# A change to a kernel

A Trainium2 kernel in raw Bass. Each change is traced through the code before it is run; then its result is given, and at the end why.

## The inputs

From the reference program:

~~~python
D_MODEL = 1024
BATCH = 1
SEQ = 512
DEPTH = 2
MEM_LEN = 256
RMS_EPS = 1e-6
POOL_GROUPS = 4
POOL_GROUP_W = D_MODEL // 16
POOL_W = POOL_GROUPS * POOL_GROUP_W
POOL_WINDOWS = (2, 4, 8, 16)
MOBA_HEADS = 4
MOBA_HD = D_MODEL // 16
MOBA_W = MOBA_HEADS * MOBA_HD
MOBA_BLOCK = 256
MOBA_TOPK = 3
MOBA_Q_CHUNK = 16
ROPE_THETA = 500000.0
ROPE_DIMS = MOBA_HD // 4
DN_HEADS = 8
DN_HD = D_MODEL // 16
DN_W = DN_HEADS * DN_HD
DN_CONV = 4
DN_CHUNK = 64
N_BRANCH = 3
OFF_POOL = 0
OFF_MOBA = OFF_POOL + POOL_W
OFF_DN_QKV = OFF_MOBA + 3 * MOBA_W
OFF_DN_BETA = OFF_DN_QKV + 3 * DN_W
OFF_DN_ALPHA = OFF_DN_BETA + DN_HEADS
OFF_DN_Z = OFF_DN_ALPHA + DN_HEADS
OFF_GATE = OFF_DN_Z + DN_W
IN_COLS = OFF_GATE + N_BRANCH * D_MODEL
XA_HEADS = 4
XA_HD = D_MODEL // 8
XA_W = XA_HEADS * XA_HD
DENSE_FF = 2816
N_EXPERTS = 8
MOE_TOPK = 2
EXPERT_FF = DENSE_FF // 2
N_DENSE = (DEPTH + 1) // 2
N_MOE = DEPTH // 2
kernel_name = "hybrid_pool_moba_gdn_moe_block"
~~~

The reference program's inputs, by name, type and shape:

~~~text
x: float32 [1, 512, 1024]
mem: float32 [1, 256, 1024]
positions: int32 [1, 512]
mix_norm_g: float32 [2, 1024]
w_in: float32 [2, 1024, 6160]
pool_w: float32 [2, 4, 64, 64]
pool_scale: float32 [2, 256]
dn_conv_w: float32 [2, 4, 1536]
dn_a_log: float32 [2, 8]
dn_dt_bias: float32 [2, 8]
dn_norm_g: float32 [2, 64]
w_up_pool: float32 [2, 256, 1024]
w_up_moba: float32 [2, 256, 1024]
w_up_dn: float32 [2, 512, 1024]
w_out: float32 [2, 1024, 1024]
xa_norm_g: float32 [2, 1024]
mem_norm_g: float32 [2, 1024]
xa_wq: float32 [2, 1024, 512]
xa_wkv: float32 [2, 1024, 1024]
xa_wo: float32 [2, 512, 1024]
ffn_norm_g: float32 [2, 1024]
dense_w_gate_up: float32 [1, 1024, 5632]
dense_w_down: float32 [1, 2816, 1024]
moe_router: float32 [1, 1024, 8]
moe_w_gate_up: float32 [1, 8, 1024, 2816]
moe_w_down: float32 [1, 8, 1408, 1024]
final_norm_g: float32 [1024]
~~~

## The kernel

This version passes the check below. Parts that the changes do not touch are left out, as marked.

~~~python
from contextlib import ExitStack
import numpy as np
import concourse.bass as bass
from concourse import mybir
F32 = mybir.dt.float32
F32R = mybir.dt.float32r
I32 = mybir.dt.int32
ALU = mybir.AluOpType
ACT = mybir.ActivationFunctionType
AX = mybir.AxisListType
P = 128
SEQ = 512
D = 1024
DEPTH = 2
MEM = 256
KT = D // P
TT = SEQ // P
RMS_EPS = 1e-6
POOL_WINDOWS = (2, 4, 8, 16)
HD = 64
PAIRS = 4
CH = 64
NC = SEQ // CH
MOBA_PAIRS = 2
XH = 4
FF = 1408
FT = FF // P
NE = 8
DENSE_PARTS = 2
UNIT = KT * P
BIG = FT * P
MIX_UNITS = 2 + 2 + MOBA_PAIRS * 2 + PAIRS * 4 + KT * 4 + KT + 4 + XH * 2 + KT // 2
LEVELS = 6
ROPE_HALF = 8
ROPE_THETA = 500000.0
NEG = -1e30
MAGIC = 12582912.0
V_MIXG, V_XAG, V_MEMG, V_FFNG, V_FING = 0, 8, 16, 24, 32
V_CONV = 40
V_POOLS = 88
V_DNG = 90
V_ALOG = 91
V_DTB = 95
V_DENSE = 99
NV = 100
C_ID, C_ONE, C_BONE, C_ROT, C_UB, C_VB = 0, 128, 256, 384, 512, 640
C_V64, C_U64, C_LOW, C_UPI, C_ID64, C_LV1 = 768, 832, 896, 960, 1024, 1088
C_LVT = 1152
C_CAUS = C_LVT + LEVELS * 64
C_CNT = C_CAUS + SEQ
C_FREQ = C_CNT + 2 * SEQ
C_RANK = C_FREQ + 1
C_EPS = C_RANK + NE
NCST = C_EPS + 1
def constants():
    c = np.zeros((P, NCST), np.float32)
    p = np.arange(P)[:, None]
    j = np.arange(P)[None, :]
    same = (p // HD) == (j // HD)
    c[:, C_ID:C_ID + P] = p == j
    c[:, C_ONE:C_ONE + P] = 1
    c[:, C_BONE:C_BONE + P] = same
    jd = j % HD
    c[:, C_ROT:C_ROT + P] = (1.0 * ((p == j - ROPE_HALF) & (jd >= ROPE_HALF) & (jd < 2 * ROPE_HALF))
                             - 1.0 * ((p == j + ROPE_HALF) & (jd < ROPE_HALF)))
    c[:, C_UB:C_UB + P] = same & (p <= j)
    c[:, C_VB:C_VB + P] = same & (p > j)
    r = p % CH
    k = np.arange(CH)[None, :]
    c[:, C_V64:C_V64 + CH] = r > k
    c[:, C_U64:C_U64 + CH] = r <= k
    c[:, C_LOW:C_LOW + CH] = r > k
    c[:, C_UPI:C_UPI + CH] = k >= r
    c[:, C_ID64:C_ID64 + CH] = r == k
    for l in range(LEVELS):
        s = 1 << l
        low = (r // (2 * s) == k // (2 * s)) & (r % (2 * s) >= s) & (k % (2 * s) < s)
        up = (r // (2 * s) == k // (2 * s)) & (k % (2 * s) >= s) & (r % (2 * s) < s)
        if l == 0:
            c[:, C_LV1:C_LV1 + CH] = low
        c[:, C_LVT + l * CH:C_LVT + (l + 1) * CH] = up
    t = np.arange(SEQ)[None, :]
    c[:, C_CAUS:C_CAUS + SEQ] = np.where(t - (SEQ - P) <= p, 0.0, NEG)
    for b in range(2):
        w = np.where(p < HD, POOL_WINDOWS[2 * b], POOL_WINDOWS[2 * b + 1])
        c[:, C_CNT + b * SEQ:C_CNT + (b + 1) * SEQ] = 1.0 / np.minimum(t + 1, w)
    freq = np.power(np.float32(ROPE_THETA), -np.arange(ROPE_HALF, dtype=np.float32) * np.float32(2.0) / np.float32(16))
    d = np.arange(P) % HD
    c[:, C_FREQ] = np.where(d < 2 * ROPE_HALF, freq[d % ROPE_HALF], 0.0)
    c[:, C_RANK:C_RANK + NE] = NE - np.arange(NE)[None, :]
    c[:, C_EPS] = RMS_EPS
    return c
def program(nc, x_t, mem_t, pos, cst, vec, wsm, wst, wdn, out_t):
    ctx = ExitStack()
    with ctx:
        def sb(name, shape, dt=F32):
            return ctx.enter_context(nc.sbuf_tensor(name, shape, dt))
        def sem(name):
            return ctx.enter_context(nc.semaphore(name))
        X = sb("X", [P, KT, SEQ])
        h_hi = sb("h_hi", [P, KT, SEQ], F32R)
        h_lo = sb("h_lo", [P, KT, SEQ], F32R)
        C = sb("C", [P, NCST])
        vecs = sb("vecs", [P, NV])
        NSM = 2 * P + KT * 16 + KT * NE
        wsmall = sb("wsmall", [P, NSM])
        raw = sb("raw", [P, 2, BIG])
        w_hi = sb("w_hi", [P, 2, BIG], F32R)
        w_lo = sb("w_lo", [P, 2, BIG], F32R)
        ropeC = sb("ropeC", [P, SEQ])
        ropeS = sb("ropeS", [P, SEQ])
        rinv = sb("rinv", [P, SEQ])
        tA = sb("tA", [P, SEQ])
        tB = sb("tB", [P, SEQ])
        tC = sb("tC", [P, SEQ])
        tD = sb("tD", [P, SEQ])
        tE = sb("tE", [P, SEQ])
        B_hi = sb("B_hi", [P, FT, SEQ], F32R)
        B_lo = sb("B_lo", [P, FT, SEQ], F32R)
        AR_COLS = 11500
        with ExitStack() as same:
            def first(name, shape, dt):
                return same.enter_context(nc.sbuf_tensor(name, shape, dt))
            M_hi = first("M_hi", [P, KT, SEQ], F32R)
            M_lo = first("M_lo", [P, KT, SEQ], F32R)
        with ExitStack() as same:
            N_hi = first("N_hi", [P, KT, MEM], F32R)
            N_lo = first("N_lo", [P, KT, MEM], F32R)
        AR = sb("AR", [P, AR_COLS])
        at = [0]
        def arena(*shape):
            n = int(np.prod(shape))
            a = AR[:, at[0]:at[0] + n]
            at[0] += n
            assert at[0] <= AR_COLS, at[0]
            if len(shape) == 2:
                return a.rearrange("p (a b) -> p a b", a=shape[0])
            if len(shape) == 3:
                return a.rearrange("p (a b c) -> p a b c", a=shape[0], b=shape[1])
            return a
        ps = ctx.enter_context(nc.psum_tensor("ps", [P, 8, SEQ], F32))
        ident = C[:, C_ID:C_ID + P]
        id64 = C[:, C_ID64:C_ID64 + CH]
        at[0] = 0
# ... lines 145 to 152 left out
        at[0] = 0
        px = [arena(16 + SEQ) for _ in range(2)]
        pw = [arena(16 + SEQ) for _ in range(2)]
        at[0] = 0
# ... lines 157 to 165 left out
        end_cv, at[0] = at[0], at_cv
        XX, MT, P1 = (arena(NC, CH) for _ in range(3))
        at[0] = end_cv
# ... lines 169 to 172 left out
        St = arena(CH)
        vn = arena(CH)
        ost = arena(NC)
        at[0] = 0
        cg = arena(NE, SEQ)
        lg, oh1, oh2, tt1, comb = (arena(TT, NE) for _ in range(5))
        m1, m2, m3 = (arena(TT) for _ in range(3))
        cb = arena(TT, P)
        gu = arena(SEQ)
        at[0] = 2 * KT * MEM
        xv = arena(2, XH * P)
        xvh = arena(2, P)
# ... lines 185 to 190 left out
        at[0] = 0
# ... lines 192 to 199 left out
        raw_full = [sem(f"raw_full{s}") for s in range(2)]
        raw_free = [sem(f"raw_free{s}") for s in range(2)]
        hi_full = [sem(f"hi_full{s}") for s in range(2)]
        split_full = [sem(f"split_full{s}") for s in range(2)]
        split_free = [sem(f"split_free{s}") for s in range(2)]
        pool_own = sem("pool_own")
        act_own = sem("act_own")
        dve_own = sem("dve_own")
        acc_free = [sem(f"acc_free{s}") for s in range(2)]
        to_act = sem("to_act")
        to_dve = sem("to_dve")
        act_pe = sem("act_pe")
        dve_pe = sem("dve_pe")
        act_dve = sem("act_dve")
        dve_act = sem("dve_act")
        dve_sp = sem("dve_sp")
        store_out = sem("store_out")
        block = ctx.enter_context(nc.Block())
        @block.sync
        def _(sp):
            sp.dma_start(C[:, :], cst).then_inc(load_cst, 16)
            sp.dma_start(tA[:, :].bitcast(I32), pos.to_broadcast([P, SEQ])).then_inc(load_pos, 16)
            sp.dma_start(X[:, :, :], x_t).then_inc(load_x, 16)
            for s in range(2):
                sp.sem_inc(raw_free[s], 1)
            with sp.Fori(0, DEPTH) as lay:
                sp.wait_ge(dve_sp, 1).then_inc(dve_sp, -1)
                sp.dma_start(vecs[:, :], vec[bass.ds(lay, 1)].rearrange("a p n -> (a p) n")).then_inc(load_vec, 16)
                sp.dma_start(wsmall[:, :], wsm[bass.ds(lay, 1)].rearrange("a p n -> (a p) n")).then_inc(load_sm, 16)
                with sp.Fori(0, MIX_UNITS // 2) as i:
                    for s in range(2):
                        sp.wait_ge(raw_free[s], 1).then_inc(raw_free[s], -1)
                        sp.dma_start(raw[:, s, 0:UNIT],
                                     wst[bass.ds(lay * (MIX_UNITS + DENSE_PARTS * 2 * FT) + i * 2 + s, 1)]
                                     .rearrange("a p n -> (a p) n")).then_inc(raw_full[s], 16)
                with sp.Fori(0, lay * (NE - DENSE_PARTS) + DENSE_PARTS) as e:
                    with sp.Fori(0, FT) as i:
                        for s in range(2):
                            sp.wait_ge(raw_free[s], 1).then_inc(raw_free[s], -1)
                            sp.dma_start(raw[:, s, 0:UNIT],
                                         wst[bass.ds(lay * (MIX_UNITS + DENSE_PARTS * 2 * FT) + MIX_UNITS
                                                     + e * (2 * FT) + i * 2 + s, 1)]
                                         .rearrange("a p n -> (a p) n")).then_inc(raw_full[s], 16)
                    with sp.Fori(0, KT // 2) as i:
                        for s in range(2):
                            sp.wait_ge(raw_free[s], 1).then_inc(raw_free[s], -1)
                            sp.dma_start(raw[:, s, :],
                                         wdn[bass.ds(lay * (DENSE_PARTS * KT) + e * KT + i * 2 + s, 1)]
                                         .rearrange("a p n -> (a p) n")).then_inc(raw_full[s], 16)
            for s in range(2):
                sp.wait_ge(raw_free[s], 1).then_inc(raw_free[s], -1)
                sp.dma_start(raw[:, s, 0:UNIT], wst[0:1].rearrange("a p n -> (a p) n")).then_inc(raw_full[s], 16)
            sp.wait_ge(dve_sp, 1).then_inc(dve_sp, -1)
            sp.wait_ge(dve_sp, 1).then_inc(dve_sp, -1)
            sp.dma_start(out_t, final).then_inc(store_out, 16)
            sp.wait_ge(store_out, 16)
        @block.gpsimd
        def _(pool):
            def rest(s, n):
                pool.wait_ge(hi_full[s], 1).then_inc(hi_full[s], -1)
                nc.gpsimd.tensor_tensor(w_lo[:, s, 0:n], raw[:, s, 0:n], w_hi[:, s, 0:n].bitcast(F32),
                                        ALU.subtract).then_inc(pool_own, 1)
                pool.wait_ge(pool_own, 1).then_inc(pool_own, -1)
                pool.sem_inc(raw_free[s], 1)
                pool.sem_inc(split_full[s], 1)
            with pool.Fori(0, DEPTH) as lay:
                with pool.Fori(0, MIX_UNITS // 2):
                    for s in range(2):
                        rest(s, UNIT)
                with pool.Fori(0, lay * (NE - DENSE_PARTS) + DENSE_PARTS):
                    with pool.Fori(0, FT):
                        for s in range(2):
                            rest(s, UNIT)
                    with pool.Fori(0, KT // 2):
                        for s in range(2):
                            rest(s, BIG)
        @block.tensor
        def _(pe):
            mm = nc.tensor.matmul
            def prod3(acc, whi, wlo, xhi, xlo, start, stop):
                mm(acc, wlo, xhi, start=start, stop=False)
                mm(acc, whi, xlo, start=False, stop=False)
                return mm(acc, whi, xhi, start=False, stop=stop)
            def unit(s, hi, lo, n=SEQ, nk=KT):
                pe.wait_ge(split_full[s], 1).then_inc(split_full[s], -1)
                pe.wait_ge(acc_free[s], 1).then_inc(acc_free[s], -1)
                for k in range(nk):
                    last = prod3(ps[:, s, 0:n], w_hi[:, s, k * P:(k + 1) * P], w_lo[:, s, k * P:(k + 1) * P],
                                 hi[:, k, 0:n], lo[:, k, 0:n], k == 0, k == nk - 1)
                return last
            def sumsq(n=SEQ):
                for k in range(KT):
                    pe.wait_ge(act_pe, 1).then_inc(act_pe, -1)
                    mm(ps[:, 2, 0:n], C[:, C_ONE:C_ONE + P], (tA, tE)[k % 2][:, 0:n],
                       start=(k == 0), stop=(k == KT - 1)).then_inc(to_act, 1)
            def both(o, a, b, n):
                for h in range(2):
# ... lines 297 to 304 left out
            with pe.Fori(0, DEPTH) as lay:
# ... lines 306 to 366 left out
                with pe.Fori(0, PAIRS):
# ... lines 368 to 377 left out
                    Q, K, V = (qkv[:, i, :] for i in range(3))
# ... lines 379 to 469 left out
                        last.then_inc(to_dve, 1)
                sumsq()
                pe.wait_ge(dve_pe, 1).then_inc(dve_pe, -1)
                for t in range(TT):
                    for k in range(KT):
                        c = 2 * P + KT * 16 + k * NE
                        for part in (h_lo, h_hi):
                            last = mm(ps[:, 4 + t, 0:NE], part[:, k, t * P:(t + 1) * P].bitcast(F32), wsmall[:, c:c + NE],
                                      start=(k == 0 and part is h_lo), stop=(k == KT - 1 and part is h_hi))
                last.then_inc(to_dve, 1)
                with pe.Fori(0, NE):
                    pe.wait_ge(dve_pe, 1).then_inc(dve_pe, -1)
                    for t in range(TT):
                        last = mm(ps[:, 3, t * P:(t + 1) * P], cb[:, t, :], ident, start=True, stop=True)
                    last.then_inc(to_dve, 1)
                pe.wait_ge(dve_pe, 1).then_inc(dve_pe, -1)
                with pe.Fori(0, lay * (NE - DENSE_PARTS) + DENSE_PARTS):
                    with pe.Fori(0, FT):
                        unit(0, h_hi, h_lo).then_inc(to_act, 1)
                        unit(1, h_hi, h_lo).then_inc(to_dve, 1)
                    pe.wait_ge(dve_pe, 1).then_inc(dve_pe, -1)
                    with pe.Fori(0, KT // 2):
                        for s in range(2):
                            unit(s, B_hi, B_lo, nk=FT).then_inc(to_dve, 1)
            sumsq()
        @block.scalar
        def _(act):
            def fn(out, in_, f, *posts, **kw):
                nc.scalar.activation(out, in_, f, **kw).then_inc(act_own, 1)
                act.wait_ge(act_own, 1).then_inc(act_own, -1)
                for p in posts:
                    act.sem_inc(p, 1)
            def rsqrt(out, in_, scale, *posts):
                fn(out, in_, ACT.Ln, scale=scale, bias=C[0:out.shape[0], C_EPS:C_EPS + 1])
                fn(out, out, ACT.Exp, *posts, scale=-0.5)
            def norm(src, n=SEQ):
                for k in range(KT):
                    if k >= 2:
                        act.wait_ge(to_act, 1).then_inc(to_act, -1)
                    fn((tA, tE)[k % 2][:, 0:n], src[:, k, 0:n], ACT.Square, act_pe)
                for _ in range(2):
                    act.wait_ge(to_act, 1).then_inc(to_act, -1)
                rsqrt(rinv[:, 0:n], ps[:, 2, 0:n], 1.0 / D, act_dve)
            def high(s, n=UNIT):
                act.wait_ge(raw_full[s], 16).then_inc(raw_full[s], -16)
                act.wait_ge(split_free[s], 1).then_inc(split_free[s], -1)
                nc.scalar.activation(w_hi[:, s, 0:n], raw[:, s, 0:n], ACT.Copy).then_inc(hi_full[s], 1)
# ... lines 517 to 525 left out
            with act.Fori(0, DEPTH) as lay:
# ... lines 527 to 557 left out
                with act.Fori(0, PAIRS):
# ... lines 559 to 574 left out
                    for l in range(1, LEVELS):
                        act.wait_ge(to_act, 1).then_inc(to_act, -1)
                        fn(P1.rearrange("p a b -> p (a b)"), ps[:, 2, :], ACT.Copy, act_pe)
                    act.wait_ge(to_act, 1).then_inc(to_act, -1)
                    fn(Uu.rearrange("p a b -> p (a b)"), ps[:, 2, :], ACT.Copy)
                    fn(wT.rearrange("p a b -> p (a b)"), ps[:, 3, :], ACT.Copy, act_pe)
                    act.wait_ge(dve_act, 1).then_inc(dve_act, -1)
                    rsqrt(ost, ost, 1.0 / HD, act_dve)
                with act.Fori(0, KT):
                    act.wait_ge(dve_act, 1).then_inc(dve_act, -1)
                    for b, s in enumerate((0, 1, 0)):
                        act.wait_ge(to_act, 1).then_inc(to_act, -1)
                        act.sem_inc(split_free[s], 1)
                        fn(gts[b][:, :], ps[:, s, :], ACT.Sigmoid, acc_free[s], act_dve)
# ... lines 589 to 618 left out
                norm(X)
                act.wait_ge(dve_act, 1).then_inc(dve_act, -1)
                fn(m3, m3, ACT.Exp, act_dve)
                with act.Fori(0, lay * (NE - DENSE_PARTS) + DENSE_PARTS):
                    def hidden(n):
                        act.wait_ge(to_act, 1).then_inc(to_act, -1)
                        act.sem_inc(split_free[0], 1)
                        act.wait_ge(dve_act, 1).then_inc(dve_act, -1)
                        fn(gu, ps[:, 0, :], ACT.Silu, acc_free[0], act_dve)
                        for s in range(2):
                            high(s, n)
                    with act.Fori(0, FT - 1):
                        hidden(UNIT)
                    hidden(BIG)
                    with act.Fori(0, KT // 2 - 1):
                        for s in range(2):
                            high(s, BIG)
                    for s in range(2):
                        high(s, UNIT)
                act.wait_ge(dve_act, 1).then_inc(dve_act, -1)
            act.wait_ge(dve_act, 1).then_inc(dve_act, -1)
            norm(X)
        @block.vector
        def _(dve):
            V = nc.vector
            def v(ins, *posts):
                ins.then_inc(dve_own, 1)
                dve.wait_ge(dve_own, 1).then_inc(dve_own, -1)
                for p in posts:
                    dve.sem_inc(p, 1)
            def parts(src, hi, lo, *posts):
                v(V.tensor_copy(hi, src))
                v(V.tensor_tensor(lo, src, hi.bitcast(F32), ALU.subtract), *posts)
            def tile_of(t, i):
                return t[:, bass.ds(i, 1), :].rearrange("p a n -> p (a n)")
            def norm(src, g, hi, lo, n=SEQ):
                dve.wait_ge(act_dve, 1).then_inc(act_dve, -1)
                for k in range(KT):
                    tmp = (tB, tC)[k % 2][:, 0:n]
                    v(V.scalar_tensor_tensor(out=tmp, in0=src[:, k, 0:n], scalar=vecs[:, g + k:g + k + 1],
                                             in1=rinv[:, 0:n], op0=ALU.mult, op1=ALU.mult))
                    parts(tmp, hi[:, k, 0:n], lo[:, k, 0:n])
                dve.sem_inc(dve_pe, 1)
# ... lines 662 to 685 left out
            with dve.Fori(0, DEPTH) as lay:
# ... lines 687 to 859 left out
                            x = tile_of(X, i * 4 + 2 * s + jj)
                            v(V.tensor_tensor(x, x, ps[:, (s, 2 + s)[jj], :], ALU.add), *((acc_free[s],) if jj else ()))
                dve.sem_inc(dve_act, 1)
                norm(X, V_FFNG, h_hi, h_lo)
                dve.wait_ge(to_dve, 1).then_inc(to_dve, -1)
                v(V.tensor_copy(lg, ps[:, 4:8, 0:NE]))
                rank = C[:, None, C_RANK:C_RANK + NE].to_broadcast([P, TT, NE])
                def spread(m):
                    return m[:, :, None].to_broadcast([P, TT, NE])
# ... lines 869 to 877 left out
                v(V.tensor_tensor(m3, m2, m1, ALU.subtract), dve_act)
                dve.wait_ge(act_dve, 1).then_inc(act_dve, -1)
                v(V.tensor_scalar(m1, m3, 1.0, None, ALU.add))
                v(V.reciprocal(m1, m1))
                v(V.tensor_tensor(m2, m3, m1, ALU.mult))
                v(V.tensor_tensor(oh1, oh1, spread(m1), ALU.mult))
                v(V.tensor_tensor(oh2, oh2, spread(m2), ALU.mult))
                v(V.tensor_tensor(comb, oh1, oh2, ALU.add))
                v(V.tensor_scalar(comb.rearrange("p a b -> p (a b)"), comb.rearrange("p a b -> p (a b)"),
                                  vecs[:, V_DENSE:V_DENSE + 1], None, ALU.max))
                with dve.Fori(0, NE) as e:
                    v(V.tensor_copy(cb, comb[:, :, bass.ds(e, 1)].to_broadcast([P, TT, P])), dve_pe)
                    dve.wait_ge(to_dve, 1).then_inc(to_dve, -1)
                    v(V.tensor_copy(tile_of(cg, e), ps[:, 3, :]))
                dve.sem_inc(dve_pe, 1)
                dve.sem_inc(dve_act, 1)
                with dve.Fori(0, lay * (NE - DENSE_PARTS) + DENSE_PARTS) as e:
                    with dve.Fori(0, FT) as i:
                        dve.wait_ge(act_dve, 1).then_inc(act_dve, -1)
                        dve.wait_ge(to_dve, 1).then_inc(to_dve, -1)
                        dve.sem_inc(split_free[1], 1)
                        v(V.tensor_tensor(tB[:, :], gu, ps[:, 1, :], ALU.mult), acc_free[1], dve_act)
                        v(V.tensor_tensor(tB[:, :], tB[:, :], tile_of(cg, e), ALU.mult))
                        parts(tB[:, :], tile_of(B_hi, i), tile_of(B_lo, i))
                    dve.sem_inc(dve_pe, 1)
                    with dve.Fori(0, KT // 2) as i:
                        for s in range(2):
                            dve.wait_ge(to_dve, 1).then_inc(to_dve, -1)
                            dve.sem_inc(split_free[s], 1)
                            x = tile_of(X, i * 2 + s)
                            v(V.tensor_tensor(x, x, ps[:, s, :], ALU.add), acc_free[s])
                dve.sem_inc(dve_act, 1)
                dve.sem_inc(dve_sp, 1)
            dve.wait_ge(act_dve, 1).then_inc(act_dve, -1)
            for k in range(KT):
                v(V.scalar_tensor_tensor(out=final[:, k, :], in0=X[:, k, :],
# ... lines 914 to 951 left out
def kernel(**inputs):
# ... lines 953 to 955 left out
    stream, down = [], []
    vec = np.zeros((DEPTH, P, NV), np.float32)
    small = np.zeros((DEPTH, P, 2 * P + KT * 16 + KT * NE), np.float32)
    for l in range(DEPTH):
# ... lines 960 to 971 left out
        vec[l, :, V_DNG] = np.concatenate([a["dn_norm_g"][l]] * 2)
        for c, name in ((V_ALOG, "dn_a_log"), (V_DTB, "dn_dt_bias")):
            vec[l, :, c:c + PAIRS] = np.repeat(a[name][l].reshape(PAIRS, 2).T, HD, axis=0)
        vec[l, :, V_DENSE] = 1 - l % 2
        for b in range(4):
            r = slice((b % 2) * HD, (b % 2 + 1) * HD)
            c = (b // 2) * P + (b % 2) * HD
# ... lines 979 to 982 left out
    arrays = {
# ... lines 984 to 986 left out
        "cst": constants(),
        "vec": vec,
        "wsm": small,
        "wst": np.concatenate(stream, axis=0),
        "wdn": np.concatenate(down, axis=0),
    }
    arrays = {k: np.ascontiguousarray(v) for k, v in arrays.items()}
    args = [nc.dram_tensor(k, v.shape, mybir.dt.from_np(v.dtype), kind="ExternalInput").ap() for k, v in arrays.items()]
    out = nc.dram_tensor("out_t", (P, KT, SEQ), F32, kind="ExternalOutput").ap()
# ... lines 996 to 1000 left out
~~~

## The check

Each version is built for the chip and then run in the instruction-level simulator with its race detector on. The run must end, and the outputs must be finite and agree with the reference within bounds. A version can fail by a data race, a semaphore race, a deadlock, NaN or inf, wrong values, a read of memory that it has not written, or a refusal by the build. The simulator fills memory that was never written with NaN and refuses most reads of bytes that still belong to an earlier tile.

## Change 1, to the kernel above

~~~diff
--- before.py
+++ after.py
@@ -27,6 +27,10 @@
 FT = FF // P
 NE = 8
 DENSE_PARTS = 2
+CAP = 256
+PASSES = SEQ // CAP
+NQ = NE * PASSES
+ST = CAP // P
 UNIT = KT * P
 BIG = FT * P
 MIX_UNITS = 2 + 2 + MOBA_PAIRS * 2 + PAIRS * 4 + KT * 4 + KT + 4 + XH * 2 + KT // 2
@@ -41,8 +45,10 @@
 V_DNG = 90
 V_ALOG = 91
 V_DTB = 95
-V_DENSE = 99
-NV = 100
+V_ROUTED = 99
+V_PART = 100
+V_NPART = V_PART + NE
+NV = V_NPART + 1
 C_ID, C_ONE, C_BONE, C_ROT, C_UB, C_VB = 0, 128, 256, 384, 512, 640
 C_V64, C_U64, C_LOW, C_UPI, C_ID64, C_LV1 = 768, 832, 896, 960, 1024, 1088
 C_LVT = 1152
@@ -51,7 +57,13 @@
 C_FREQ = C_CNT + 2 * SEQ
 C_RANK = C_FREQ + 1
 C_EPS = C_RANK + NE
-NCST = C_EPS + 1
+C_SU = C_EPS + 1
+C_SLOT = C_SU + P
+C_JPASS = C_SLOT + CAP
+C_JPART = C_JPASS + NQ
+C_JNUM = C_JPART + NQ
+C_JLT = C_JNUM + NQ + 1
+NCST = C_JLT + NQ * NQ
 def constants():
     c = np.zeros((P, NCST), np.float32)
     p = np.arange(P)[:, None]
@@ -89,6 +101,13 @@
     c[:, C_FREQ] = np.where(d < 2 * ROPE_HALF, freq[d % ROPE_HALF], 0.0)
     c[:, C_RANK:C_RANK + NE] = NE - np.arange(NE)[None, :]
     c[:, C_EPS] = RMS_EPS
+    c[:, C_SU:C_SU + P] = p < j
+    c[:, C_SLOT:C_SLOT + CAP] = np.arange(CAP)
+    q = np.arange(NQ)
+    c[:, C_JPASS:C_JPASS + NQ] = (q % PASSES) * CAP
+    c[:, C_JPART:C_JPART + NQ] = q // PASSES
+    c[:, C_JNUM:C_JNUM + NQ + 1] = np.arange(NQ + 1)
+    c[:, C_JLT:C_JLT + NQ * NQ] = (q[None, :] < q[:, None]).reshape(-1)
     return c
 def program(nc, x_t, mem_t, pos, cst, vec, wsm, wst, wdn, out_t):
     ctx = ExitStack()
@@ -110,6 +129,7 @@
         ropeC = sb("ropeC", [P, SEQ])
         ropeS = sb("ropeS", [P, SEQ])
         rinv = sb("rinv", [P, SEQ])
+        jobs = sb("jobs", [P, NQ + 2], I32)
         tA = sb("tA", [P, SEQ])
         tB = sb("tB", [P, SEQ])
         tC = sb("tC", [P, SEQ])
@@ -126,6 +146,11 @@
         with ExitStack() as same:
             N_hi = first("N_hi", [P, KT, MEM], F32R)
             N_lo = first("N_lo", [P, KT, MEM], F32R)
+        with ExitStack() as same:
+            Y_hi = first("Y_hi", [P, ST, D], F32R)
+            Y_lo = first("Y_lo", [P, ST, D], F32R)
+            Pm = first("Pm", [P, TT, CAP], F32R)
+            PT = first("PT", [P, ST, SEQ], F32R)
         AR = sb("AR", [P, AR_COLS])
         at = [0]
         def arena(*shape):
@@ -173,12 +198,23 @@
         St = arena(CH)
         vn = arena(CH)
         ost = arena(NC)
-        at[0] = 0
-        cg = arena(NE, SEQ)
-        lg, oh1, oh2, tt1, comb = (arena(TT, NE) for _ in range(5))
+        at[0] = 2 * ST * D + TT * CAP + ST * SEQ
+        hF = arena(KT, SEQ)
+        yF = hF[:, :, 0:CAP]
+        lg, oh1, oh2, tt1, comb, mask, rk = (arena(TT, NE) for _ in range(7))
         m1, m2, m3 = (arena(TT) for _ in range(3))
-        cb = arena(TT, P)
-        gu = arena(SEQ)
+        cnt = arena(NE)
+        flag = arena(NQ)
+        jpos = arena(NQ)
+        jw = arena(NQ, NQ)
+        jw2 = arena(NQ + 1, NQ)
+        jpart = arena(NQ + 1)
+        jbase = arena(NQ + 1)
+        jn = arena(1)
+        rj = arena(TT)
+        cj = arena(TT)
+        ws = arena(ST)
+        gu, hid = tB[:, 0:CAP], tC[:, 0:CAP]
         at[0] = 2 * KT * MEM
         xv = arena(2, XH * P)
         xvh = arena(2, P)
@@ -214,6 +250,11 @@
         dve_act = sem("dve_act")
         dve_sp = sem("dve_sp")
         store_out = sem("store_out")
+        dve_pool = sem("dve_pool")
+        pool_dve = sem("pool_dve")
+        H_hi = h_hi[:, :, :].rearrange("p (t a) s -> p t (a s)", a=2)
+        H_lo = h_lo[:, :, :].rearrange("p (t a) s -> p t (a s)", a=2)
+        hg, hh = B_lo, B_hi
         block = ctx.enter_context(nc.Block())
         @block.sync
         def _(sp):
@@ -222,33 +263,33 @@
             sp.dma_start(X[:, :, :], x_t).then_inc(load_x, 16)
             for s in range(2):
                 sp.sem_inc(raw_free[s], 1)
+            for s in range(2):
+                sp.wait_ge(raw_free[s], 1).then_inc(raw_free[s], -1)
+                sp.dma_start(raw[:, s, 0:UNIT], wst[s:s + 1].rearrange("a p n -> (a p) n")).then_inc(raw_full[s], 16)
             with sp.Fori(0, DEPTH) as lay:
                 sp.wait_ge(dve_sp, 1).then_inc(dve_sp, -1)
                 sp.dma_start(vecs[:, :], vec[bass.ds(lay, 1)].rearrange("a p n -> (a p) n")).then_inc(load_vec, 16)
                 sp.dma_start(wsmall[:, :], wsm[bass.ds(lay, 1)].rearrange("a p n -> (a p) n")).then_inc(load_sm, 16)
-                with sp.Fori(0, MIX_UNITS // 2) as i:
+                wbase = lay * (MIX_UNITS + DENSE_PARTS * 2 * FT)
+                dbase = lay * (DENSE_PARTS * KT)
+                def load_pair(src, at, n):
                     for s in range(2):
                         sp.wait_ge(raw_free[s], 1).then_inc(raw_free[s], -1)
-                        sp.dma_start(raw[:, s, 0:UNIT],
-                                     wst[bass.ds(lay * (MIX_UNITS + DENSE_PARTS * 2 * FT) + i * 2 + s, 1)]
-                                     .rearrange("a p n -> (a p) n")).then_inc(raw_full[s], 16)
-                with sp.Fori(0, lay * (NE - DENSE_PARTS) + DENSE_PARTS) as e:
-                    with sp.Fori(0, FT) as i:
-                        for s in range(2):
-                            sp.wait_ge(raw_free[s], 1).then_inc(raw_free[s], -1)
-                            sp.dma_start(raw[:, s, 0:UNIT],
-                                         wst[bass.ds(lay * (MIX_UNITS + DENSE_PARTS * 2 * FT) + MIX_UNITS
-                                                     + e * (2 * FT) + i * 2 + s, 1)]
-                                         .rearrange("a p n -> (a p) n")).then_inc(raw_full[s], 16)
+                        sp.dma_start(raw[:, s, 0:n], src[bass.ds(at + s, 1)].rearrange("a p n -> (a p) n")) \
+                            .then_inc(raw_full[s], 16)
+                with sp.Fori(0, MIX_UNITS // 2 - 1) as i:
+                    load_pair(wst, wbase + 2 + i * 2, UNIT)
+                load_pair(wst, wbase + MIX_UNITS, UNIT)
+                sp.wait_ge(dve_sp, 1).then_inc(dve_sp, -1)
+                n_jobs = sp.value_load(jobs[0:1, NQ + 1:NQ + 2], min_val=1, max_val=NQ)
+                with sp.Fori(0, n_jobs) as j:
+                    e = sp.value_load(jobs[0:1, bass.ds(j, 1)], min_val=0, max_val=NE - 1)
+                    with sp.Fori(0, FT - 1) as i:
+                        load_pair(wst, wbase + MIX_UNITS + e * (2 * FT) + 2 + i * 2, UNIT)
                     with sp.Fori(0, KT // 2) as i:
-                        for s in range(2):
-                            sp.wait_ge(raw_free[s], 1).then_inc(raw_free[s], -1)
-                            sp.dma_start(raw[:, s, :],
-                                         wdn[bass.ds(lay * (DENSE_PARTS * KT) + e * KT + i * 2 + s, 1)]
-                                         .rearrange("a p n -> (a p) n")).then_inc(raw_full[s], 16)
-            for s in range(2):
-                sp.wait_ge(raw_free[s], 1).then_inc(raw_free[s], -1)
-                sp.dma_start(raw[:, s, 0:UNIT], wst[0:1].rearrange("a p n -> (a p) n")).then_inc(raw_full[s], 16)
+                        load_pair(wdn, dbase + e * KT + i * 2, BIG)
+                    e1 = sp.value_load(jobs[0:1, bass.ds(j + 1, 1)], min_val=0, max_val=NE)
+                    load_pair(wst, wbase + MIX_UNITS + e1 * (2 * FT), UNIT)
             sp.wait_ge(dve_sp, 1).then_inc(dve_sp, -1)
             sp.wait_ge(dve_sp, 1).then_inc(dve_sp, -1)
             sp.dma_start(out_t, final).then_inc(store_out, 16)
@@ -262,17 +303,23 @@
                 pool.wait_ge(pool_own, 1).then_inc(pool_own, -1)
                 pool.sem_inc(raw_free[s], 1)
                 pool.sem_inc(split_full[s], 1)
-            with pool.Fori(0, DEPTH) as lay:
+            for s in range(2):
+                rest(s, UNIT)
+            with pool.Fori(0, DEPTH):
                 with pool.Fori(0, MIX_UNITS // 2):
                     for s in range(2):
                         rest(s, UNIT)
-                with pool.Fori(0, lay * (NE - DENSE_PARTS) + DENSE_PARTS):
-                    with pool.Fori(0, FT):
-                        for s in range(2):
-                            rest(s, UNIT)
-                    with pool.Fori(0, KT // 2):
-                        for s in range(2):
-                            rest(s, BIG)
+                pool.wait_ge(dve_pool, 1).then_inc(dve_pool, -1)
+                n_jobs = pool.value_load(jobs[0:1, NQ + 1:NQ + 2], min_val=1, max_val=NQ)
+                with pool.Fori(0, n_jobs):
+                    pool.sem_inc(pool_dve, 1)
+                    with pool.Fori(0, FT) as i:
+                        pool.wait_ge(dve_pool, 1).then_inc(dve_pool, -1)
+                        t = hh[:, bass.ds(i, 1), :].rearrange("p a n -> p (a n)")
+                        nc.gpsimd.tensor_tensor(t[:, CAP:2 * CAP], hid, t[:, 0:CAP].bitcast(F32),
+                                                ALU.subtract).then_inc(pool_own, 1)
+                        pool.wait_ge(pool_own, 1).then_inc(pool_own, -1)
+                        pool.sem_inc(pool_dve, 1)
         @block.tensor
         def _(pe):
             mm = nc.tensor.matmul
@@ -286,6 +333,13 @@
                 for k in range(nk):
                     last = prod3(ps[:, s, 0:n], w_hi[:, s, k * P:(k + 1) * P], w_lo[:, s, k * P:(k + 1) * P],
                                  hi[:, k, 0:n], lo[:, k, 0:n], k == 0, k == nk - 1)
+                return last
+            def narrow(s, src, nk):
+                pe.wait_ge(split_full[s], 1).then_inc(split_full[s], -1)
+                pe.wait_ge(acc_free[s], 1).then_inc(acc_free[s], -1)
+                for k in range(nk):
+                    last = prod3(ps[:, s, 0:CAP], w_hi[:, s, k * P:(k + 1) * P], w_lo[:, s, k * P:(k + 1) * P],
+                                 src[:, k, 0:CAP], src[:, k, CAP:2 * CAP], k == 0, k == nk - 1)
                 return last
             def sumsq(n=SEQ):
                 for k in range(KT):
@@ -470,27 +524,87 @@
                         last.then_inc(to_dve, 1)
                 sumsq()
                 pe.wait_ge(dve_pe, 1).then_inc(dve_pe, -1)
+                for i in range(2 * TT):
+                    t, b = i // 2, 2 + i % 2
+                    if i >= 2:
+                        pe.wait_ge(dve_pe, 1).then_inc(dve_pe, -1)
+                    for a in range(4):
+                        last = nc.tensor.transpose(ps[:, b, a * P:(a + 1) * P],
+                                                   hF[:, (i % 2) * 4 + a, t * P:(t + 1) * P], ident)
+                    last.then_inc(to_dve, 1)
                 for t in range(TT):
                     for k in range(KT):
                         c = 2 * P + KT * 16 + k * NE
-                        for part in (h_lo, h_hi):
-                            last = mm(ps[:, 4 + t, 0:NE], part[:, k, t * P:(t + 1) * P].bitcast(F32), wsmall[:, c:c + NE],
-                                      start=(k == 0 and part is h_lo), stop=(k == KT - 1 and part is h_hi))
+                        last = mm(ps[:, 4 + t, 0:NE], hF[:, k, t * P:(t + 1) * P], wsmall[:, c:c + NE],
+                                  start=(k == 0), stop=(k == KT - 1))
                 last.then_inc(to_dve, 1)
-                with pe.Fori(0, NE):
-                    pe.wait_ge(dve_pe, 1).then_inc(dve_pe, -1)
-                    for t in range(TT):
-                        last = mm(ps[:, 3, t * P:(t + 1) * P], cb[:, t, :], ident, start=True, stop=True)
+                for _ in range(3):
+                    pe.wait_ge(dve_pe, 1).then_inc(dve_pe, -1)
+                for t in range(TT):
+                    for u in range(t + 1):
+                        mm(ps[:, 4, t * NE:(t + 1) * NE], C[:, C_SU:C_SU + P] if u == t else C[:, C_ONE:C_ONE + P],
+                           mask[:, u, :], start=(u == 0), stop=(u == t))
+                for u in range(TT):
+                    last = mm(ps[:, 4, TT * NE:(TT + 1) * NE], C[:, C_ONE:C_ONE + P], mask[:, u, :],
+                              start=(u == 0), stop=(u == TT - 1))
+                last.then_inc(to_dve, 1)
+                pe.wait_ge(dve_pe, 1).then_inc(dve_pe, -1)
+                n_jobs = pe.value_load(jobs[0:1, NQ + 1:NQ + 2], min_val=1, max_val=NQ)
+                with pe.Fori(0, n_jobs):
+                    pe.wait_ge(dve_pe, 1).then_inc(dve_pe, -1)
+                    for f in range(KT):
+                        b = 2 + f % 4
+                        if f >= 4:
+                            if f % 2:
+                                pe.wait_ge(dve_pe, 1).then_inc(dve_pe, -1)
+                            else:
+                                pe.wait_ge(act_pe, 1).then_inc(act_pe, -1)
+                        for h, part in enumerate((H_hi, H_lo)):
+                            for t in range(TT):
+                                last = mm(ps[:, b, h * CAP:(h + 1) * CAP], part[:, t, f * P:(f + 1) * P], Pm[:, t, :],
+                                          start=(t == 0), stop=(t == TT - 1))
+                        last.then_inc(to_dve if f % 2 else to_act, 1)
+                    for st in range(ST):
+                        for t in range(TT):
+                            last = nc.tensor.transpose(ps[:, 6 + st, t * P:(t + 1) * P],
+                                                       Pm[:, t, st * P:(st + 1) * P].bitcast(F32), ident)
+                        last.then_inc(to_act, 1)
+                    for _ in range(2):
+                        pe.wait_ge(dve_pe, 1).then_inc(dve_pe, -1)
+                    for _ in range(4):
+                        pe.wait_ge(act_pe, 1).then_inc(act_pe, -1)
+                    for st in range(ST):
+                        for t in range(TT):
+                            last = mm(ps[:, 6, st:st + 1], Pm[:, t, st * P:(st + 1) * P].bitcast(F32), cj[:, t:t + 1],
+                                      start=(t == 0), stop=(t == TT - 1))
                     last.then_inc(to_dve, 1)
-                pe.wait_ge(dve_pe, 1).then_inc(dve_pe, -1)
-                with pe.Fori(0, lay * (NE - DENSE_PARTS) + DENSE_PARTS):
                     with pe.Fori(0, FT):
-                        unit(0, h_hi, h_lo).then_inc(to_act, 1)
-                        unit(1, h_hi, h_lo).then_inc(to_dve, 1)
+                        narrow(0, hg, KT).then_inc(to_act, 1)
+                        narrow(1, hg, KT).then_inc(to_dve, 1)
                     pe.wait_ge(dve_pe, 1).then_inc(dve_pe, -1)
                     with pe.Fori(0, KT // 2):
                         for s in range(2):
-                            unit(s, B_hi, B_lo, nk=FT).then_inc(to_dve, 1)
+                            narrow(s, hh, FT).then_inc(to_act, 1)
+                    pe.wait_ge(act_pe, 1).then_inc(act_pe, -1)
+                    for i in range(2 * ST):
+                        st, half = i // 2, i % 2
+                        for a in range(4):
+                            last = nc.tensor.transpose(ps[:, 2 + i, a * P:(a + 1) * P],
+                                                       yF[:, half * 4 + a, st * P:(st + 1) * P], ident)
+                        last.then_inc(to_act, 1)
+                    for i in range(2 * ST):
+                        pe.wait_ge(dve_pe, 1).then_inc(dve_pe, -1)
+                    for f in range(KT):
+                        b = (6, 7, 2, 3, 4, 5)[f % 6]
+                        if f >= 6:
+                            pe.wait_ge(dve_pe, 1).then_inc(dve_pe, -1)
+                        for part in (Y_lo, Y_hi):
+                            for st in range(ST):
+                                last = mm(ps[:, b, :], part[:, st, f * P:(f + 1) * P], PT[:, st, :],
+                                          start=(part is Y_lo and st == 0), stop=(part is Y_hi and st == ST - 1))
+                        last.then_inc(to_dve, 1)
+                    for f in range(6):
+                        pe.wait_ge(dve_pe, 1).then_inc(dve_pe, -1)
             sumsq()
         @block.scalar
         def _(act):
@@ -503,6 +617,7 @@
                 fn(out, in_, ACT.Ln, scale=scale, bias=C[0:out.shape[0], C_EPS:C_EPS + 1])
                 fn(out, out, ACT.Exp, *posts, scale=-0.5)
             def norm(src, n=SEQ):
+                act.preload_act_table_set("natural_log_exp_and_others")
                 for k in range(KT):
                     if k >= 2:
                         act.wait_ge(to_act, 1).then_inc(to_act, -1)
@@ -580,6 +695,7 @@
                     fn(wT.rearrange("p a b -> p (a b)"), ps[:, 3, :], ACT.Copy, act_pe)
                     act.wait_ge(dve_act, 1).then_inc(dve_act, -1)
                     rsqrt(ost, ost, 1.0 / HD, act_dve)
+                act.preload_act_table(ACT.Sigmoid)
                 with act.Fori(0, KT):
                     act.wait_ge(dve_act, 1).then_inc(dve_act, -1)
                     for b, s in enumerate((0, 1, 0)):
@@ -619,23 +735,33 @@
                 norm(X)
                 act.wait_ge(dve_act, 1).then_inc(dve_act, -1)
                 fn(m3, m3, ACT.Exp, act_dve)
-                with act.Fori(0, lay * (NE - DENSE_PARTS) + DENSE_PARTS):
-                    def hidden(n):
+                act.preload_act_table(ACT.Silu)
+                act.wait_ge(dve_act, 1).then_inc(dve_act, -1)
+                n_jobs = act.value_load(jobs[0:1, NQ + 1:NQ + 2], min_val=1, max_val=NQ)
+                with act.Fori(0, n_jobs):
+                    for f in range(0, KT, 2):
+                        act.wait_ge(to_act, 1).then_inc(to_act, -1)
+                        fn(hg[:, f, :], ps[:, 2 + f % 4, :], ACT.Copy, act_pe)
+                    for st in range(ST):
+                        act.wait_ge(to_act, 1).then_inc(to_act, -1)
+                        fn(PT[:, st, :], ps[:, 6 + st, :], ACT.Copy, act_pe)
+                    with act.Fori(0, FT):
                         act.wait_ge(to_act, 1).then_inc(to_act, -1)
                         act.sem_inc(split_free[0], 1)
                         act.wait_ge(dve_act, 1).then_inc(dve_act, -1)
-                        fn(gu, ps[:, 0, :], ACT.Silu, acc_free[0], act_dve)
+                        fn(gu, ps[:, 0, 0:CAP], ACT.Silu, acc_free[0], act_dve)
+                    act.wait_ge(dve_act, 1).then_inc(dve_act, -1)
+                    with act.Fori(0, KT // 2) as i:
                         for s in range(2):
-                            high(s, n)
-                    with act.Fori(0, FT - 1):
-                        hidden(UNIT)
-                    hidden(BIG)
-                    with act.Fori(0, KT // 2 - 1):
-                        for s in range(2):
-                            high(s, BIG)
-                    for s in range(2):
-                        high(s, UNIT)
-                act.wait_ge(dve_act, 1).then_inc(dve_act, -1)
+                            act.wait_ge(to_act, 1).then_inc(to_act, -1)
+                            act.sem_inc(split_free[s], 1)
+                            fn(yF[:, bass.ds(i * 2 + s, 1), :].rearrange("p a n -> p (a n)"), ps[:, s, 0:CAP],
+                               ACT.Copy, acc_free[s])
+                    act.sem_inc(act_pe, 1)
+                    for i in range(2 * ST):
+                        st, half = i // 2, i % 2
+                        act.wait_ge(to_act, 1).then_inc(to_act, -1)
+                        fn(Y_hi[:, st, half * SEQ:(half + 1) * SEQ], ps[:, 2 + i, :], ACT.Copy, act_dve, scale=ws[:, st:st + 1])
             act.wait_ge(dve_act, 1).then_inc(dve_act, -1)
             norm(X)
         @block.vector
@@ -860,7 +986,15 @@
                             x = tile_of(X, i * 4 + 2 * s + jj)
                             v(V.tensor_tensor(x, x, ps[:, (s, 2 + s)[jj], :], ALU.add), *((acc_free[s],) if jj else ()))
                 dve.sem_inc(dve_act, 1)
-                norm(X, V_FFNG, h_hi, h_lo)
+                dve.wait_ge(act_dve, 1).then_inc(act_dve, -1)
+                for k in range(KT):
+                    v(V.scalar_tensor_tensor(out=hF[:, k, :], in0=X[:, k, :], scalar=vecs[:, V_FFNG + k:V_FFNG + k + 1],
+                                             in1=rinv[:, :], op0=ALU.mult, op1=ALU.mult))
+                dve.sem_inc(dve_pe, 1)
+                for i in range(2 * TT):
+                    dve.wait_ge(to_dve, 1).then_inc(to_dve, -1)
+                    c = slice((i % 2) * SEQ, (i % 2 + 1) * SEQ)
+                    parts(ps[:, 2 + i % 2, :], H_hi[:, i // 2, c], H_lo[:, i // 2, c], dve_pe)
                 dve.wait_ge(to_dve, 1).then_inc(to_dve, -1)
                 v(V.tensor_copy(lg, ps[:, 4:8, 0:NE]))
                 rank = C[:, None, C_RANK:C_RANK + NE].to_broadcast([P, TT, NE])
@@ -880,32 +1014,86 @@
                 v(V.tensor_scalar(m1, m3, 1.0, None, ALU.add))
                 v(V.reciprocal(m1, m1))
                 v(V.tensor_tensor(m2, m3, m1, ALU.mult))
+                v(V.tensor_tensor(mask, oh1, oh2, ALU.add))
                 v(V.tensor_tensor(oh1, oh1, spread(m1), ALU.mult))
                 v(V.tensor_tensor(oh2, oh2, spread(m2), ALU.mult))
                 v(V.tensor_tensor(comb, oh1, oh2, ALU.add))
-                v(V.tensor_scalar(comb.rearrange("p a b -> p (a b)"), comb.rearrange("p a b -> p (a b)"),
-                                  vecs[:, V_DENSE:V_DENSE + 1], None, ALU.max))
-                with dve.Fori(0, NE) as e:
-                    v(V.tensor_copy(cb, comb[:, :, bass.ds(e, 1)].to_broadcast([P, TT, P])), dve_pe)
+                every = vecs[:, None, V_PART:V_PART + NE].to_broadcast([P, TT, NE])
+                for m in (comb, mask):
+                    v(V.scalar_tensor_tensor(out=m, in0=m, scalar=vecs[:, V_ROUTED:V_ROUTED + 1], in1=every,
+                                             op0=ALU.mult, op1=ALU.add), *((dve_pe,) if m is mask else ()))
+                dve.wait_ge(to_dve, 1).then_inc(to_dve, -1)
+                v(V.scalar_tensor_tensor(out=rk, in0=ps[:, 4, 0:TT * NE].rearrange("p (a b) -> p a b", a=TT), scalar=1.0,
+                                         in1=mask, op0=ALU.add, op1=ALU.mult))
+                v(V.tensor_scalar(rk, rk, 1.0, None, ALU.subtract))
+                v(V.tensor_copy(cnt, ps[:, 4, TT * NE:(TT + 1) * NE]))
+                v(V.tensor_tensor(flag.rearrange("p (a b) -> p a b", a=NE), cnt[:, :, None].to_broadcast([P, NE, PASSES]),
+                                  C[:, C_JPASS:C_JPASS + NQ].rearrange("p (a b) -> p a b", a=NE), ALU.is_gt))
+                v(V.memset(flag[:, 0:1], 1.0))
+                v(V.tensor_tensor(jw, C[:, C_JLT:C_JLT + NQ * NQ].rearrange("p (a b) -> p a b", a=NQ),
+                                  flag[:, None, :].to_broadcast([P, NQ, NQ]), ALU.mult))
+                v(V.tensor_reduce(jpos, jw, AX.X, ALU.add))
+                v(V.tensor_reduce(jn, flag, AX.X, ALU.add))
+                for table, col in ((jpart, C_JPART), (jbase, C_JPASS)):
+                    v(V.tensor_tensor(jw2, jpos[:, None, :].to_broadcast([P, NQ + 1, NQ]),
+                                      C[:, C_JNUM:C_JNUM + NQ + 1, None].to_broadcast([P, NQ + 1, NQ]), ALU.is_equal))
+                    for w in (flag, C[:, col:col + NQ]):
+                        v(V.tensor_tensor(jw2, jw2, w[:, None, :].to_broadcast([P, NQ + 1, NQ]), ALU.mult))
+                    v(V.tensor_reduce(table, jw2, AX.X, ALU.add))
+                v(V.tensor_scalar(jw2[:, :, 0], C[:, C_JNUM:C_JNUM + NQ + 1], jn[:, 0:1], vecs[:, V_NPART:V_NPART + 1],
+                                  ALU.is_equal, ALU.mult))
+                v(V.tensor_tensor(jobs[:, 0:NQ + 1], jpart, jw2[:, :, 0], ALU.add))
+                v(V.tensor_copy(jobs[:, NQ + 1:NQ + 2], jn), dve_sp, dve_pe, dve_act, dve_pool)
+                def split(s, n):
+                    dve.wait_ge(raw_full[s], 16).then_inc(raw_full[s], -16)
+                    v(V.tensor_copy(w_hi[:, s, 0:n], raw[:, s, 0:n]))
+                    v(V.tensor_tensor(w_lo[:, s, 0:n], raw[:, s, 0:n], w_hi[:, s, 0:n].bitcast(F32), ALU.subtract),
+                      raw_free[s], split_full[s])
+                n_jobs = dve.value_load(jobs[0:1, NQ + 1:NQ + 2], min_val=1, max_val=NQ)
+                with dve.Fori(0, n_jobs) as j:
+                    e = dve.value_load(jobs[0:1, bass.ds(j, 1)], min_val=0, max_val=NE - 1)
+                    v(V.tensor_scalar(rj, rk[:, :, bass.ds(e, 1)].rearrange("p a b -> p (a b)"), jbase[:, bass.ds(j, 1)],
+                                      None, ALU.subtract))
+                    v(V.tensor_copy(cj, comb[:, :, bass.ds(e, 1)].rearrange("p a b -> p (a b)")))
+                    for t in range(TT):
+                        v(V.tensor_scalar(Pm[:, t, :], C[:, C_SLOT:C_SLOT + CAP], rj[:, t:t + 1], None, ALU.is_equal))
+                    dve.sem_inc(dve_pe, 1)
+                    for f in range(1, KT, 2):
+                        dve.wait_ge(to_dve, 1).then_inc(to_dve, -1)
+                        v(V.tensor_copy(hg[:, f, :], ps[:, 2 + f % 4, :]), dve_pe)
                     dve.wait_ge(to_dve, 1).then_inc(to_dve, -1)
-                    v(V.tensor_copy(tile_of(cg, e), ps[:, 3, :]))
-                dve.sem_inc(dve_pe, 1)
-                dve.sem_inc(dve_act, 1)
-                with dve.Fori(0, lay * (NE - DENSE_PARTS) + DENSE_PARTS) as e:
-                    with dve.Fori(0, FT) as i:
+                    v(V.tensor_copy(ws, ps[:, 6, 0:ST]))
+                    dve.sem_inc(dve_act, 1)
+                    def hidden(i, n):
+                        dve.wait_ge(split_free[0], 1).then_inc(split_free[0], -1)
+                        split(0, n)
                         dve.wait_ge(act_dve, 1).then_inc(act_dve, -1)
                         dve.wait_ge(to_dve, 1).then_inc(to_dve, -1)
-                        dve.sem_inc(split_free[1], 1)
-                        v(V.tensor_tensor(tB[:, :], gu, ps[:, 1, :], ALU.mult), acc_free[1], dve_act)
-                        v(V.tensor_tensor(tB[:, :], tB[:, :], tile_of(cg, e), ALU.mult))
-                        parts(tB[:, :], tile_of(B_hi, i), tile_of(B_lo, i))
+                        dve.wait_ge(pool_dve, 1).then_inc(pool_dve, -1)
+                        v(V.tensor_tensor(hid, gu, ps[:, 1, 0:CAP], ALU.mult), acc_free[1], dve_act)
+                        v(V.tensor_copy(hh[:, bass.ds(i, 1), 0:CAP].rearrange("p a n -> p (a n)"), hid), dve_pool)
+                        split(1, n)
+                    with dve.Fori(0, FT - 1) as i:
+                        hidden(i, UNIT)
+                    hidden(FT - 1, BIG)
+                    dve.wait_ge(pool_dve, 1).then_inc(pool_dve, -1)
                     dve.sem_inc(dve_pe, 1)
-                    with dve.Fori(0, KT // 2) as i:
+                    with dve.Fori(0, KT // 2 - 1):
                         for s in range(2):
-                            dve.wait_ge(to_dve, 1).then_inc(to_dve, -1)
-                            dve.sem_inc(split_free[s], 1)
-                            x = tile_of(X, i * 2 + s)
-                            v(V.tensor_tensor(x, x, ps[:, s, :], ALU.add), acc_free[s])
+                            dve.wait_ge(split_free[s], 1).then_inc(split_free[s], -1)
+                            split(s, BIG)
+                    for s in range(2):
+                        dve.wait_ge(split_free[s], 1).then_inc(split_free[s], -1)
+                        split(s, UNIT)
+                    for i in range(2 * ST):
+                        st, half = i // 2, i % 2
+                        c = slice(half * SEQ, (half + 1) * SEQ)
+                        dve.wait_ge(act_dve, 1).then_inc(act_dve, -1)
+                        v(V.scalar_tensor_tensor(out=Y_lo[:, st, c], in0=ps[:, 2 + i, :], scalar=ws[:, st:st + 1],
+                                                 in1=Y_hi[:, st, c].bitcast(F32), op0=ALU.mult, op1=ALU.subtract), dve_pe)
+                    for f in range(KT):
+                        dve.wait_ge(to_dve, 1).then_inc(to_dve, -1)
+                        v(V.tensor_tensor(X[:, f, :], X[:, f, :], ps[:, (6, 7, 2, 3, 4, 5)[f % 6], :], ALU.add), dve_pe)
                 dve.sem_inc(dve_act, 1)
                 dve.sem_inc(dve_sp, 1)
             dve.wait_ge(act_dve, 1).then_inc(act_dve, -1)
@@ -972,7 +1160,9 @@
         vec[l, :, V_DNG] = np.concatenate([a["dn_norm_g"][l]] * 2)
         for c, name in ((V_ALOG, "dn_a_log"), (V_DTB, "dn_dt_bias")):
             vec[l, :, c:c + PAIRS] = np.repeat(a[name][l].reshape(PAIRS, 2).T, HD, axis=0)
-        vec[l, :, V_DENSE] = 1 - l % 2
+        vec[l, :, V_ROUTED] = l % 2
+        vec[l, :, V_PART:V_PART + DENSE_PARTS] = 1 - l % 2
+        vec[l, :, V_NPART] = NE if l % 2 else DENSE_PARTS
         for b in range(4):
             r = slice((b % 2) * HD, (b % 2 + 1) * HD)
             c = (b // 2) * P + (b % 2) * HD
@@ -987,7 +1177,7 @@
         "cst": constants(),
         "vec": vec,
         "wsm": small,
-        "wst": np.concatenate(stream, axis=0),
+        "wst": np.concatenate(stream + [stream[0][0:1]] * 2, axis=0),
         "wdn": np.concatenate(down, axis=0),
     }
     arrays = {k: np.ascontiguousarray(v) for k, v in arrays.items()}
~~~

### Trace

1. Hunks in order, no judgement.
   - Constants: `CAP=256`, `PASSES=2`, `NQ=16`, `ST=2`. `NV` goes from 100 to 109 and `NCST` from 3082 to 3771.
   - `jobs` [P,18] I32 is new. `Y_hi`, `Y_lo`, `Pm`, `PT` alias AR, and the MoE arena is relaid.
   - New semaphores `dve_pool` and `pool_dve`. `H_hi`/`H_lo` view h; `hg`=B_lo, `hh`=B_hi.
   - SP: weight loads are driven by `jobs`. Pool: `rest` covers mix units and each layer's first FFN pair, then the hidden low part.
   - PE: transposes, router, counts, gather, narrow products, scatter. Banks 0 to 7.
   - ACT: copies, Silu, table preloads. DVE: job table, `split`, Y, X. Host: vec columns, two padding units in wst.

2. Space. AR: Y 2·2048, Pm 1024, PT 1024, giving 6144, which equals `at[0] = 2 * ST * D + TT * CAP + ST * SEQ`. hF ends at 10240, seven [4,8] tables at 10464, m1..m3 at 10476, cnt 10484, flag 10500, jpos 10516, jw 10772, jw2 11044, jpart and jbase 11078, jn 11079, rj, cj and ws 11089. This is under 11500. The visible SBUF columns are X 4096, h 8192, C 3771, vecs 109, wsmall 448, raw/w 8448, eight [P,512] tiles 4096, B 11264, AR 11500, jobs 18: 51942 columns, 207768 bytes. The Trainium skill puts the usable size near 208 KiB, or 212992 bytes. It fits with about 5,000 bytes over, as far as the printed allocations go.

3. Weight units. MIX_UNITS = 2+2+4+16+32+8+4+8+4 = 80.
   - SP loads units 0,1 before the layers, then 39 pairs (units 2..79), then the first FFN pair. That is 82, against pool's 2 + 80 `rest` calls.
   - A job then needs 10 pairs, 4 down pairs, and the next job's first pair. DVE splits 11 pairs in `hidden`, 3 BIG pairs and 1 UNIT pair. Both give 15.
   - Sizes: `hidden(FT - 1, BIG)` prepares the first down pair; the last splits are UNIT. They match the loads.
   - Does e1 run past wst? The top row is (80+44)+80+8·22+1 = 381; rows are 124+256+2 = 382. In layer 0, e1=2 lands on layer 1's base. wdn tops at 16+56+7 = 79 of 80.
   - ACT's own high calls in the mix are partly left out; the printed pool count requires 80 per layer.

4. Two engines now wait on raw_full, and both pool and DVE raise raw_free. Could the wrong one be met? DVE's first split of slot 0 follows `dve.wait_ge(split_free[0], 1)`, raised after PE consumed a unit that ACT and pool had already prepared. Slot 1's follows `to_dve` from narrow(1). ACT's first layer-1 use follows the `dve_act` raised after all DVE splits. SP must consume a raw_free before each load, so pool's and DVE's increments alternate through that load. The semaphores stay ordered.

5. split_free. Slot 0 in hidden: ACT raises FT, DVE waits FT. In the down part ACT raises 4 per slot, DVE waits 3+1. Slot 1 in hidden has neither. Balanced.

6. dve_pe before jobs. DVE posts 1 (hF), 8 (`parts`), 1 (mask) = 10. PE takes 1, then 6 at i=2..7, then 3 = 10. At i=2 bank 2 is rewritten only after the i=0 `parts`. Then one post and one wait for `jobs`.
   Per job DVE posts Pm 1, odd f 4, hidden end 1, Y 4, X 8 = 18. PE takes 1, f=5 and 7, two more, 1, 4, f=6 and 7, six more = 18.

7. act_pe per job: ACT posts 4 even f, 2 PT, 1 yF = 7; PE takes f=4,6, then 4, then 1 = 7. dve_act: jobs 1/1, per job 1+11 posts against 11+1 waits. The removed layer-end wait is replaced by the wait after the FT loop. act_dve per job 11+4 each way.

8. pool_dve: pool posts 1 at job start plus 11; DVE waits 11 plus the one after the loop. Trip i=0 uses the opening credit; i=5 waits for low part 4 before `hid` is overwritten; the end wait covers i=10 before PE reads hh. dve_pool: 1 for jobs, 11 per job. Pool reads only SBUF (tC, hh), which is legal.

9. PSUM banks. Gather f=4 reuses bank 2 after ACT's f=0 copy; f=5 bank 3 after DVE's f=1. Bank 6 takes Pm transposes, ACT copies them, and PE waits four more act_pe before ws in bank 6. Banks 2..5 then hold Y transposes. DVE reads 2+i after ACT's `act_dve`, so their two reads of that bank are ordered. Scatter starts after four dve_pe; f=6 reuses bank 6 after X[0], and all eight reads are consumed before the next gather.
   The count matmuls open several groups in bank 4 with `start`. The Trainium skill's PSUM page says a first matmul clears bits over the bank, not data, and that only a still-open group loses its sum. Each group closes before the next; gather halves and ws columns do likewise.

10. Routing values. `C_SU` is p<j, so rank is exclusive; (prefix+1)·mask−1 gives −1 where unrouted. Subtracting base 0 or 256 leaves slots 0..255. Layer 0: mask 1 for two parts, counts 512, flags for q=0..3, jpos 0..3, four jobs with parts 0,0,1,1 and bases 0,256,0,256; jobs[4] = 0+2. In layer 1 flag 0 is forced, so an empty expert 0 gives a zero Pm and adds zero. At most 16 jobs, so index j+1 is at most 16, inside 18 columns.

11. Shapes. H transposes place feature tile half·4+a at half·512+a·128. Gather is [tokens,features]ᵀ·[tokens,slots]. Low halves sit at columns 256..511, as `narrow` reads them. yF transposes give slots on partitions, so `scale=ws[:, st:st + 1]` is per slot. Scatter is [slots,features]ᵀ·[slots,tokens], in X's layout. One nonzero per Pm column keeps both parts separate, so precision is kept.

12. First reads. hF is written whole before transposition; yF columns 0:256 before theirs; ws by DVE before the `dve_act` that ACT waits on; gu by ACT before `act_dve`; jobs columns 0..17 before all four posts. Pm is rewritten next job only after DVE has received scatter results, later on PE than ws. Is `jobs` rewritten in layer 1 before SP's last read? SP must pass the vec load of layer 1 that DVE's layer depends on; the load wait itself is in left-out lines, but DVE's later splits also need SP's later loads. It closes.

13. Operands. Each vector instruction takes at most one PSUM tensor (`parts`, Y_lo, X, rk). Transposes are F32 to F32. The remaining doubt is in builder calls: `preload_act_table_set`, `value_load`, a scalar at `jbase[:, bass.ds(j, 1)]`, and merging a trailing size-one dimension of `rk`. Nothing printed contradicts them, and the Trainium skill does not say how the builder treats them.

14. Deadlock test. DVE in `hidden` waits for split_free[0], which ACT raises before its own `dve_act` wait; then raw_full, for which SP needs only the earlier raw_free. No cycle appears, and SP's final pair waits on DVE's last BIG splits, which do not need that pair.

15. Weighing. No fault was found. The riskiest new access is the shared w_hi/w_lo slot, now written by DVE after ACT and pool; the `split_free` and `to_dve` waits before each `split` close it. The forecast is that it passes, with builder refusal as the main residue.

Verdict before the run: it passes the check (chance of passing: 81 in 100).

### Result

The version passed the check.

## Why change 1 passed

A near version failed with a semaphore race:

~~~text
SemaphoreRace: DVE (I-4006) waits for semaphore $130 pool_dve >= 1, which can be met by Pool (I-311) (incremented it to 1) and also by Pool (I-303) (incremented it to 2): on hardware the wait may pass after either.
~~~

From that version to this one:

~~~diff
--- before.py
+++ after.py
@@ -318,5 +318,7 @@
                         t = hh[:, bass.ds(i, 1), :].rearrange("p a n -> p (a n)")
                         nc.gpsimd.tensor_tensor(t[:, CAP:2 * CAP], hid, t[:, 0:CAP].bitcast(F32),
-                                                ALU.subtract).then_inc(pool_dve, 1)
+                                                ALU.subtract).then_inc(pool_own, 1)
+                        pool.wait_ge(pool_own, 1).then_inc(pool_own, -1)
+                        pool.sem_inc(pool_dve, 1)
         @block.tensor
         def _(pe):
~~~

The easiest place to break was the end of a job. `pool_dve` has two sources in Pool: the opening `pool.sem_inc(pool_dve, 1)` of each job, and one credit per low part. After the eleventh low part nothing makes Pool wait for DVE before the next job's opening credit.

The near version hung the low-part credit on the subtract itself, `.then_inc(pool_dve, 1)`. That fires when the subtract completes, while the opening credit runs on the sequencer. The message names both sources, I-311 and I-303, for DVE's wait I-4006. Likely I-311 is the last subtract, I-303 the next job's opening credit, and I-4006 the wait after `hidden(FT - 1, BIG)`; the message does not print the loop trips. An early pass there would let PE read `hh` before its low half landed (not run).

The passing code increments `pool_own` on the subtract, then `pool.wait_ge(pool_own, 1)`, then `pool.sem_inc(pool_dve, 1)`. Completion is thus known before either later credit, and one sequencer issues both credits in order.

The rule that a wait must not be satisfiable by two unordered increments comes from the message. The Trainium skill's PSUM page adds that the sequencer waits only for earlier instructions' dispatch.

On a chip. No chip run of this version is shown, and a pass in the simulator leaves that open.

The trace in hindsight. The forecast was right.

Step 8 is nearest to deciding the case. Its count, 1 + 11 posts against 11 + 1 waits, is right, but the near version has the same count. It says "the end wait covers i=10" without quoting the `pool_own` wait, which alone makes that so. Step 4 tests unordered increments for the weight semaphores but not for `pool_dve`, and step 15 names the weight slots as the riskiest access.

Steps 3, 4 and 12 rest partly on left-out lines: ACT's earlier `high` calls, the layer-start waits and the vec-load wait. The result settles step 13's doubts about the builder calls and step 2's space doubt for this build.

To carry over. When one semaphore is raised both by an engine instruction's completion and by a later `sem_inc` on the same queue, and a wait on it can be met by either increment, check that a wait on that completion or an explicit drain stands between them, or that the `sem_inc` is ordered after the wait that counts that completion. Matching totals of increments and waits do not show it, above all across a loop's back edge.
